# A change to a kernel

A Trainium2 kernel in raw Bass. Each change is traced through the code before it is run; then its result is given, and at the end why.

## The inputs

From the reference program:

~~~python
D_MODEL = 1024
BATCH = 1
SEQ = 256
DEPTH = 2
CHUNK = 64
Q_BLOCK = 2 * CHUNK
N_META = 16
HEAD_DIM = 64
ATT_W = D_MODEL // 2
ATT_HEADS = ATT_W // HEAD_DIM
CONV_W = D_MODEL // 4
CONV_K = 31
POOL_W = D_MODEL // 4
POOL_WINDOWS = (2, 4, 8, 16)
POOL_GROUPS = len(POOL_WINDOWS)
POOL_GROUP_W = POOL_W // POOL_GROUPS
N_BRANCH = 3
IN_W = 3 * ATT_W + ATT_HEADS + 2 * CONV_W + POOL_W + N_BRANCH * D_MODEL
D_FF = ((8 * D_MODEL // 3 + 127) // 128) * 128
N_EXPERTS = 8
TOP_K = 2
D_FF_EXPERT = 7 * D_MODEL // 2
N_DENSE = (DEPTH + 1) // 2
N_MOE = DEPTH // 2
NEG_INF = -1e30
kernel_name = "hybrid_fox_conformer_pool_moe_trunk"
_drawn_inputs = setup_inputs
def setup_inputs(seed: int = 0) -> dict:
    key = jax.random.key(seed)
    ks = iter(jax.random.split(key, 32))
    nrm = lambda shape, s: jax.random.normal(next(ks), shape, jnp.float32) * s
    gain = lambda shape: 1.0 + nrm(shape, 0.02)
    return {
        "x": nrm((BATCH, SEQ, D_MODEL), 1.0),
        "meta": nrm((N_META, D_MODEL), 1.0),
        "norm_mix": gain((DEPTH, D_MODEL)),
        "w_in": nrm((DEPTH, D_MODEL, IN_W), D_MODEL ** -0.5),
        "b_in": nrm((DEPTH, IN_W), 0.02),
        "q_norm": gain((DEPTH, HEAD_DIM)),
        "k_norm": gain((DEPTH, HEAD_DIM)),
        "w_attn_o": nrm((DEPTH, ATT_W, D_MODEL), ATT_W ** -0.5),
        "conv_w": nrm((DEPTH, CONV_K, CONV_W), CONV_K ** -0.5),
        "conv_b": nrm((DEPTH, CONV_W), 0.02),
        "conv_ln_g": gain((DEPTH, CONV_W)),
        "conv_ln_b": nrm((DEPTH, CONV_W), 0.02),
        "w_conv_o": nrm((DEPTH, CONV_W, D_MODEL), CONV_W ** -0.5),
        "pool_w": nrm((DEPTH, POOL_GROUPS, POOL_GROUP_W, POOL_GROUP_W), POOL_GROUP_W ** -0.5),
        "pool_scale": gain((DEPTH, POOL_W)),
        "w_pool_o": nrm((DEPTH, POOL_W, D_MODEL), POOL_W ** -0.5),
        "w_out": nrm((DEPTH, D_MODEL, D_MODEL), D_MODEL ** -0.5),
        "norm_ffn": gain((DEPTH, D_MODEL)),
        "w_ff_gate": nrm((N_DENSE, D_MODEL, D_FF), D_MODEL ** -0.5),
        "w_ff_up": nrm((N_DENSE, D_MODEL, D_FF), D_MODEL ** -0.5),
        "w_ff_down": nrm((N_DENSE, D_FF, D_MODEL), D_FF ** -0.5),
        "w_router": nrm((N_MOE, D_MODEL, N_EXPERTS), D_MODEL ** -0.5),
        "b_router": nrm((N_MOE, N_EXPERTS), 0.01),
        "w_e_gate": nrm((N_MOE, N_EXPERTS, D_MODEL, D_FF_EXPERT), D_MODEL ** -0.5),
        "w_e_up": nrm((N_MOE, N_EXPERTS, D_MODEL, D_FF_EXPERT), D_MODEL ** -0.5),
        "w_e_down": nrm((N_MOE, N_EXPERTS, D_FF_EXPERT, D_MODEL), D_FF_EXPERT ** -0.5),
    }
def setup_inputs(seed=0):
    import zlib
    import numpy as np
    out = dict(_drawn_inputs(seed))
    spreads = {}
    factors = {'q_norm': 4.259,
     'k_norm': 3.847,
     'pool_scale': 2.718,
     'conv_b': 3.209,
     'conv_ln_g': 3.131,
     'conv_ln_b': 4.129,
     'b_router': 2.857}
    for name, (base, spread) in spreads.items():
        noise = np.random.default_rng([zlib.crc32(name.encode()), seed]).standard_normal(out[name].shape)
        drawn = base * np.exp(spread * noise) if base else spread * noise
        out[name] = __import__('jax').numpy.asarray(drawn.astype(out[name].dtype))
    for name, factor in factors.items():
        out[name] = (out[name] * factor).astype(out[name].dtype)
    return out
~~~

## The kernel

This version passes the check below. Parts that the changes do not touch are left out, as marked.

~~~python
from contextlib import ExitStack
import numpy as np
import concourse.bass as bass
from concourse import mybir
# ... lines 5 to 10 stand in the diff
P = 128
BANK = 512
BANKS = 8
def trunk_program(nc, x, meta, norm_mix, w_in, b_in, q_norm, k_norm, w_attn_o, conv_w, conv_b, conv_ln_g,
                  conv_ln_b, w_conv_o, pool_w, pool_scale, w_pool_o, w_out, norm_ffn, w_ff_gate, w_ff_up,
                  w_ff_down, w_router, b_router, w_e_gate, w_e_up, w_e_down, out):
    _, SEQ, D = x.shape
    META = meta.shape[0]
    DEPTH, _, IN_W = w_in.shape
    HD = q_norm.shape[1]
    ATT_W = w_attn_o.shape[1]
    HEADS = ATT_W // HD
    TAPS, CONV_W = conv_w.shape[1:]
    GROUPS, GW = pool_w.shape[1:3]
    POOL_W = GROUPS * GW
    D_FF = w_ff_gate.shape[2]
    EXPERTS, D_FE = w_e_gate.shape[1], w_e_gate.shape[3]
    L = META + SEQ
    assert DEPTH == 2 and SEQ == 2 * P and META == 16 and 2 * HD == P and 2 * GW == P
    KD = D // P
    QT = ATT_W // P
    CT = CONV_W // P
    PT_ = POOL_W // P
    GT = 3 * KD
    FT = D_FF // P
    ET = D_FE // P
# ... lines 37 to 40 left out
    PAD_C = TAPS - 1
    PAD_P = 16
    EPS_RMS, EPS_LN = 1e-6, 1e-5
    NEG = -1e30
# ... lines 45 to 53 stand in the diff
        def cols(w, c0, n):
            return w[:, c0:c0 + n].rearrange("(k p) n -> p k n", p=P), w.shape[0] // P, n
        blocks.append((("conv", l), *cols(w_in[l], COL_CONV, 2 * CONV_W)))
        blocks.append((("pool", l), *cols(w_in[l], COL_POOL, POOL_W)))
        for i, part in enumerate("qkv"):
# ... lines 59 to 66 left out
        if l == 0:
            for i in range(0, FT, 4):
                n = min(4, FT - i) * P
                blocks.append((("ff_gate", i // 4), *cols(w_ff_gate[0], i * P, n)))
                blocks.append((("ff_up", i // 4), *cols(w_ff_up[0], i * P, n)))
            for half in range(2):
                for k in range(0, FT, 8):
# ... lines 74 to 90 stand in the diff
        order.append(("x", kt))
    for l in range(DEPTH):
        order += [("norm", l)] + ([("param", 0), ("param", 1)] if l == 0 else [])
        order += [("conv", l, i) for i in range(2 * CT)] + [("pool", l, i) for i in range(PT_)]
# ... lines 95 to 112 left out
        if l == 0:
            order += [("norm", "ffn")]
            for f in range(FT):
                order += [("ffg", f), ("ffu", f)]
            order += [("ffd", d) for d in range(KD)]
# ... lines 118 to 152 stand in the diff
        vtok = vtok_flat.rearrange("p (j n) -> p j n", j=3)
# ... lines 154 to 178 stand in the diff
        pw = sb("pw", [P, DEPTH, PT_, P])
        wr = sb("wr", [P, KD, EXPERTS])
        wrg = sb("wrg", [P, KD, EXPERTS])
# ... lines 182 to 188 left out
        frow = sb("frow", [HEADS, L])
        qgain = sb("qgain", [P, 2])
# ... lines 191 to 211 stand in the diff
        mx = sb("mx", [P, 2, 8])
        mi = sb("mi", [P, 2, 8], U32)
        mif = sb("mif", [P, 2, 8])
        oh0 = sb("oh0", [P, 2, EXPERTS])
        oh1 = sb("oh1", [P, 2, EXPERTS])
# ... lines 217 to 228 stand in the diff
        zeroed = sem("psum_zeroed")
        pw_zeroed = sem("pool_blocks_zeroed")
# ... lines 231 to 256 left out
        m_ready = sem("mixed_ready")
# ... lines 258 to 266 left out
        routed = sem("routed")
        comb_ready = sem("combine_ready")
# ... lines 269 to 285 stand in the diff
        C_MIX, C_FFN = 0, KD
        C_Q = 2 * KD
        C_K = C_Q + QT
# ... lines 289 to 321 left out
        for half in range(2):
# ... lines 323 to 325 left out
        def wait_used(eng, n):
            name = blocks[n][0]
            if name in down_used_at:
                eng.wait_ge(down_used, down_used_at[name])
# ... lines 330 to 337 stand in the diff
                eng.wait_ge(taken, n - BANKS + 1)
            return psum[n % BANKS]
        def ready_unit(eng, name):
            eng.wait_ge(psum_ready, unit[name] + 1)
            return psum[unit[name] % BANKS]
        def wait_taken(eng, name):
# ... lines 344 to 349 stand in the diff
            return (2, 1, 0) if l == 0 else (2, 1)
        def scored(l, h, n):
            return sum(len(score_tiles(i)) * HEADS for i in range(l)) + len(score_tiles(l)) * h + n
        class Steps:
            def __init__(self, eng, semaphore):
                self.eng, self.semaphore, self.n = eng, semaphore, 0
            def did(self, instruction):
                self.n += 1
                instruction.then_inc(self.semaphore, 1)
                return self.n
            def settle(self, n=None):
                self.eng.wait_ge(self.semaphore, self.n if n is None else n)
        def load_params(eng, l):
# ... lines 363 to 375 left out
            for g in range(GROUPS):
                b = GW * (g % 2)
                eng.dma_start(pw[b:b + GW, l, g // 2, b:b + GW], pool_w[l, g]).then_inc(s_par[l], 16)
        block = ctx.enter_context(nc.Block())
        @block.sync
        def _(sp):
            sp.dma_start(xload, x[0].rearrange("(j p) n -> p j n", p=P)).then_inc(s_x, 16)
            sp.dma_start(mload, meta).then_inc(s_x, 16)
            for n, (name, src, k, cols_) in enumerate(blocks):
                if n >= RING:
                    wait_used(sp, n - RING)
# ... lines 387 to 425 stand in the diff
        @block.gpsimd
        def _(pool):
            steps = Steps(pool, pool_step)
            pool.memset(ident[:, :], 0.0).then_inc(consts, 1)
            pool.memset(ones[:, :], 1.0).then_inc(consts, 1)
            pool.memset(mean_ones[:, :], 1.0 / CONV_W).then_inc(consts, 1)
            pool.memset(tri[:, :, :], 1.0).then_inc(consts, 1)
            pool.memset(upad[:, :, 0:PAD_C], 0.0).then_inc(consts, 1)
            pool.memset(ppad[:, :, 0:PAD_P], 0.0).then_inc(consts, 1)
            pool.iota(iota_i, pattern=[[1, SLOTS]], base=0, channel_multiplier=0).then_inc(consts, 1)
# ... lines 436 to 446 left out
            for l in range(DEPTH):
# ... lines 448 to 460 left out
                for g in range(GROUPS):
                    b, c, w = GW * (g % 2), g // 2, 2 ** (g + 1)
                    total = (psa, psb)[g % 2]
# ... lines 464 to 493 left out
        def _(pe):
# ... lines 495 to 497 left out
            def project(name, w, c0, rhs, kts, t0=0, out_rows=P):
                bank = free_unit(pe, name)
                for kt in range(kts):
                    mm = nc.tensor.matmul(bank[0:out_rows, t0:L], w[:, kt, c0:c0 + P], rhs(kt), start=(kt == 0), stop=(kt == kts - 1))
                mm.then_inc(psum_ready, 1)
            def norm_sum(name, k):
                bank = free_unit(pe, name)
                for kt in range(KD):
                    pe.wait_ge(sq_ready, k * KD + kt + 1)
                    mm = nc.tensor.matmul(bank[:, 0:L], ones[:, :], sq[:, kt, :], start=(kt == 0), stop=(kt == KD - 1))
# ... lines 508 to 511 left out
            for kt in range(KD):
# ... lines 513 to 515 left out
                for j in range(2):
                    tr = nc.tensor.transpose(bank[:, TOK[j + 1][0]:TOK[j + 1][0] + P], xload[:, j, c], ident[:, :])
# ... lines 518 to 523 left out
            for l in range(DEPTH):
# ... lines 525 to 610 left out
                def scores(h):
# ... lines 612 to 615 left out
                    for j in score_tiles(l):
                        a, n = TOK[j]
                        c0, keys = S_COL[j]
                        mm = nc.tensor.matmul(bank[0:n, c0:c0 + keys], qkT[b:b + HD, i, a:a + n], qkT[b:b + HD, QT + i, 0:keys],
# ... lines 620 to 670 left out
                if l == 0:
# ... lines 672 to 680 left out
                    for half in range(2):
                        banks = []
                        for k in range(KB):
# ... lines 684 to 686 left out
                            for d in range(4):
                                if k == 0:
                                    banks.append(free_unit(pe, ("ffd", 4 * half + d)))
                                for kt in range(ks):
# ... lines 691 to 693 left out
                                    mm = nc.tensor.matmul(banks[d][:, 0:L], w[:, kt, d * P:(d + 1) * P], hidden[:, f, :],
# ... lines 695 to 699 left out
            for n in range(4):
                j, half = n // 2, n % 2
                a = TOK[j + 1][0]
                bank = free_unit(pe, ("htok", n))
                for d in range(4):
                    if j == 0:
                        wait_taken(pe, residual(3, 4 * half + d))
                    tr = nc.tensor.transpose(bank[:, d * P:(d + 1) * P], hT[:, 4 * half + d, a:a + P], ident[:, :])
                tr.then_inc(psum_ready, 1)
            bank = free_unit(pe, ("logit",))
            pe.wait_ge(wrg_ready, 1)
            for j in range(2):
                a = TOK[j + 1][0]
                for kt in range(KD):
                    mm = nc.tensor.matmul(bank[:, j * EXPERTS:(j + 1) * EXPERTS], hT[:, kt, a:a + P], wrg[:, kt, :],
                                          start=(kt == 0), stop=(kt == KD - 1))
            mm.then_inc(psum_ready, 1)
# ... lines 717 to 816 stand in the diff
            steps = Steps(act_e, act_step)
            load_params(act_e, 0)
            def root(n):
                wait_taken(act_e, (("norm", 0), ("norm", "ffn"), ("norm", 1))[n])
                a_(rms[:, 0, :], rms[:, 0, :], ACT.Sqrt).then_inc(root_ready, 1)
            def squares(n):
                for kt in range(KD):
                    wait_taken(act_e, residual(n, kt))
                    a_(sq[:, kt, :], hT[:, kt, :], ACT.Square).then_inc(sq_ready, 1)
            for l in range(DEPTH):
# ... lines 827 to 867 left out
                if l == 0:
                    squares(1)
                    root(1)
                    for f in range(FT):
                        bank = ready_unit(act_e, ("ffg", f))
                        if f >= 2:
                            wait_taken(act_e, ("ffu", f - 2))
                        a_(silu[:, f % 2, :], bank[:, 0:L], ACT.Silu).then_inc(silu_ready, 1)
            for j in range(2):
                wait_taken(act_e, ("htok", 2 * j + 1))
                if j > 0:
                    act_e.wait_ge(ss_ready, j)
                a_(tok_sq, hacc[:, j, :], ACT.Square, accum_out=ss[:, j:j + 1]).then_inc(ss_ready, 1)
            act_e.wait_ge(sms_ready, 1)
# ... lines 882 to 896 stand in the diff
            steps = Steps(dve, dve_step)
            freed = [0]
            def frees(name, instruction, count=1):
                assert unit[name] == freed[0], (name, freed[0])
                freed[0] += count
                instruction.then_inc(taken, count)
            v.memset(pw[:, :, :, :].rearrange("p l c n -> p (l c n)"), 0.0).then_inc(pw_zeroed, 1)
            for i in range(BANKS):
                v.memset(psum[i][:, :], 0.0).then_inc(zeroed, 1)
# ... lines 906 to 939 left out
            for l in range(DEPTH):
# ... lines 941 to 948 left out
                last = [0] * CT
# ... lines 950 to 1032 left out
                for h in range(HEADS):
                    bank = ready_unit(dve, ("s", l, h))
                    tiles = score_tiles(l)
# ... lines 1036 to 1052 left out
                    frees(("pt", l, h), v.tensor_copy(pt[:, :], bank[:, 0:3 * P]))
                    bank = ready_unit(dve, ("ptm", l, h))
                    frees(("ptm", l, h), v.tensor_copy(ptm[:, t0:], bank[0:META, t0:L]))
# ... lines 1056 to 1074 left out
            steps.did(v.tensor_tensor(wrg[:, :, :], wr[:, :, :],
                                      par[:, 2 * (DEPTH - 1), C_FFN:C_FFN + KD].unsqueeze(2).broadcast_to([P, KD, EXPERTS]), ALU.mult))
            v.tensor_copy(lg[:, :, :], pos[:, :, 0:8]).then_inc(wrg_ready, 1)
            for n in range(4):
# ... lines 1079 to 1084 stand in the diff
            steps.did(v.reciprocal(srs[:, :], srt[:, :]))
            steps.settle()
            bank = ready_unit(dve, ("logit",))
# ... lines 1088 to 1093 left out
            v.tensor_tensor(gap[:, :], mx[:, :, 1], mx[:, :, 0], ALU.subtract).then_inc(gap_ready, 1)
# ... lines 1095 to 1113 left out
            steps.settle()
            for j in range(2):
                v.scalar_tensor_tensor(comb[:, j, 0:EXPERTS], oh1[:, j, :], pr1[:, j:j + 1], comb[:, j, 0:EXPERTS], ALU.mult, ALU.add)\
# ... lines 1117 to 1163 stand in the diff
def kernel(**inputs):
    import concourse.bacc as bacc
# ... lines 1166 to 1168 left out
    for name in _INS:
        a = np.ascontiguousarray(inputs[name])
        arrays[f"in_{name}"] = a
        args.append(nc.dram_tensor(f"in_{name}", a.shape, mybir.dt.from_np(a.dtype), kind="ExternalInput").ap())
# ... lines 1173 to 1176 left out
~~~

## The check

Each version is built for the chip and then run in the instruction-level simulator with its race detector on. The run must end, and the outputs must be finite and agree with the reference within bounds. A version can fail by a data race, a semaphore race, a deadlock, NaN or inf, wrong values, a read of memory that it has not written, or a refusal by the build. The simulator fills memory that was never written with NaN and refuses most reads of bytes that still belong to an earlier tile. The race detector takes semaphore waits and drains, with what follows from them, as order. Queue order serves between TensorE's matmuls and transposes, except in the row-tile case below; on another engine it does not order a compute instruction's write after an earlier compute instruction's read, whatever the distance. It also counts as data races, when nothing orders them, two engines on one PSUM bank and 32-partition quadrant, reads included; two matmuls from different row tiles of one tiling mode into one bank and quadrant; and two Pool instructions in which different Q7 cores both read or both write the same 16 partitions, the cores being counted from each operand's start partition. A wait on an engine's compute instruction covers its earlier compute instructions. Most reads of SBUF or PSUM bytes last written under another tensor's name are refused, padding included.

## Change 1, to the kernel above

~~~diff
--- before.py
+++ after.py
@@ -5,6 +5,7 @@
 ALU = mybir.AluOpType
 ACT = mybir.ActivationFunctionType
 F32 = mybir.dt.float32
+F32R = mybir.dt.float32r
 I32 = mybir.dt.int32
 U32 = mybir.dt.uint32
 AX_X = mybir.AxisListType.X
@@ -45,9 +46,7 @@
     TOK = [(0, META), (META, P), (META + P, P)]
     S_COL = {2: (0, L), 1: (L, META + P), 0: (L + META + P, META)}
     SW = L + META + P + META
-    WIDTHS = (128, 144, 160, 256)
     SLOTS = SEQ
-    assert WIDTHS[-1] == SLOTS
     BW = 4096
     blocks = []
     for l in range(DEPTH):
@@ -74,17 +73,21 @@
                     n = min(8, FT - k)
                     blocks.append((("ff_down", half, k // 8), *cols(w_ff_down[0][k * P:(k + n) * P, :], half * D // 2, D // 2)))
     RING = 5
-    ERING = 7
     index = {b[0]: n for n, b in enumerate(blocks)}
     NB = len(blocks)
+    HB = BW // 2
+    RAW, SPLIT = 7, 3
     FB = ET // 4
-    EB = 3 * FB
-    assert EB % ERING == 0
-    ESEQ = [("g", 0), ("u", 0)]
-    for i in range(1, FB):
-        ESEQ += [("g", i), ("u", i), ("d", i - 1)]
-    ESEQ.append(("d", FB - 1))
+    ESEQ = []
+    for i in range(FB):
+        ESEQ += [(kind, i, h) for kind in "gu" for h in range(2)]
+        ESEQ += [("d", i - 1, h) for h in range(2)] if i else []
+    ESEQ += [("d", FB - 1, h) for h in range(2)]
+    EB = len(ESEQ)
     epos = {b: n for n, b in enumerate(ESEQ)}
+    assert EB % RAW == 0 and EB % SPLIT == 0
+    MAX_JOBS = EXPERTS + 2 * SEQ // (P + 1)
+    TABLE = MAX_JOBS + 1
     order = []
     GATES_F, GATES_H = 5, GT - 2 * HEADS
     for kt in range(KD):
@@ -118,35 +121,23 @@
     order += [("htok", n) for n in range(4)] + [("logit",), ("pos",)]
     unit = {name: n for n, name in enumerate(order)}
     NU = len(order)
-    U_PG, U_H, U_Y, U_O = 4, 5, 5 + ET, 9 + ET
+    F_PG, F_T, F_O = 2, 3, 3 + FB
+    EF = F_O + 4
+    U_PG, U_H, U_T, U_O = 2, 3, 4, 3 + 2 * FB
     EU = U_O + 4
     ctx = ExitStack()
+    mixers = ExitStack()
     with ctx:
         def sb(name, shape, dt=F32):
             return ctx.enter_context(nc.sbuf_tensor(name, shape, dt))
+        def sbm(name, shape, dt=F32):
+            return mixers.enter_context(nc.sbuf_tensor(name, shape, dt))
         def sem(name):
             return ctx.enter_context(nc.semaphore(name))
         psum = [ctx.enter_context(nc.psum_tensor(f"bank{i}", [P, BANK], F32)) for i in range(BANKS)]
         ring = sb("ring", [P, RING, BW])
-        spare = sb("spare", [P, 2 * BW])
-        gates = spare[:, 0:GT * L].rearrange("p (b d t) -> p b d t", b=3, d=KD)
-        hidden = spare[:, 0:FT * L].rearrange("p (f t) -> p f t", f=FT)
-        xload = spare[:, 0:2 * D].rearrange("p (j n) -> p j n", j=2)
-        mload = spare[0:META, 2 * D:3 * D]
         hT = sb("hT", [P, KD, L])
-        hn = sb("hn", [P, KD, L])
-        qkT = sb("qkT", [P, 2 * QT, L])
-        mT = qkT
         vT = sb("vT", [P, QT, L])
-        fbm = sb("fbm", [P, HEADS, SW])
-        sq = fbm[:, :, 0:L]
-        conv_buf = sb("conv_buf", [P, 4 * CT, L])
-        conv_in = conv_buf[:, 0:2 * CT, :]
-        cy = conv_buf[:, 2 * CT:3 * CT, :]
-        csq = conv_buf[:, 3 * CT:4 * CT, :]
-        upad = sb("upad", [P, CT, PAD_C + L])
-        ppad = sb("ppad", [P, PT_, PAD_P + L])
-        poolo = sb("poolo", [P, PT_, L])
         att_buf = sb("att_buf", [P, QT * L + 3 * ATT_W])
         attT = att_buf[:, 0:QT * L].rearrange("p (i t) -> p i t", i=QT)
         vtok_flat = att_buf[:, QT * L:QT * L + 3 * ATT_W]
@@ -154,25 +145,16 @@
         WP = PT_ * (PAD_P + L)
         psa = vtok_flat[:, 0:WP].rearrange("p (c t) -> p c t", c=PT_)
         psb = vtok_flat[:, WP:2 * WP].rearrange("p (c t) -> p c t", c=PT_)
-        sc = sb("sc", [P, 2, SW])
-        pt = sb("pt", [P, 3 * P])
-        ptm = sb("ptm", [META, L])
-        rms = sb("rms", [P, 2, L])
-        rstd = sb("rstd", [P, 2, L])
-        silu = sb("silu", [P, 2, L])
-        silu_flat = silu[:, :, :].rearrange("p a t -> p (a t)")
         ident = sb("ident", [P, P])
         ones = sb("ones", [P, P])
         mean_ones = sb("mean_ones", [P, P])
         head_ones = sb("head_ones", [P, P])
         tri = sb("tri", [P, 3, L])
         strict = tri[:, 1, META - 1:META - 1 + P]
-        iota_i = rms[:, :, :].rearrange("p a t -> p (a t)")[:, 0:SLOTS].bitcast(I32)
         iota_f = sb("iota_f", [P, SLOTS])
         rcnt = sb("rcnt", [P, PT_, PAD_P])
         NA = 2 * KD + 3 * QT + 2 * CT + PT_ + GT + 3 * CT + PT_ + 2
         NT = TAPS * CT
-        rows = silu_flat[:, 0:2 * DEPTH * P].rearrange("p (r n) -> p r n", n=P)
         par = sb("par", [P, 2 * DEPTH, P])
         bf_bc = sb("bf_bc", [P, DEPTH, HEADS])
         wf = sb("wf", [P, DEPTH, KD, HEADS])
@@ -191,21 +173,8 @@
         nmax = sb("nmax", [P, 2, 3])
         rsum = sb("rsum", [P, 2, 3])
         rinv = sb("rinv", [P, 2, 3])
-        def flat(t):
-            return t[:, :, :].rearrange("p a t -> p (a t)")
-        hacc = att_buf[:, 0:2 * D].rearrange("p (j n) -> p j n", j=2)
-        xs = flat(qkT)[:, 0:2 * D].rearrange("p (j n) -> p j n", j=2)
-        gbc = flat(vT)[:, 0:D]
-        xg = hn[:, :, 0:SLOTS]
-        fbm_flat = flat(fbm)
-        yT = fbm_flat[:, 0:KD * SLOTS].rearrange("p (d s) -> p d s", d=KD)
-        psel = fbm_flat[:, KD * SLOTS:(KD + 2) * SLOTS].rearrange("p (j s) -> p j s", j=2)
-        pgat = fbm_flat[:, (KD + 2) * SLOTS:(KD + 4) * SLOTS].rearrange("p (j s) -> p j s", j=2)
-        ytok = flat(hT)[:, 0:2 * D].rearrange("p (s n) -> p s n", s=2)
-        act = flat(conv_buf)[:, 0:8 * SLOTS].rearrange("p (b f s) -> p b f s", b=2, f=4)
-        pgT = flat(tri)[:, 0:2 * SEQ].rearrange("p (s t) -> p s t", s=2)
-        esilu = silu_flat[:, 0:2 * SLOTS].rearrange("p (b s) -> p b s", b=2)
-        tok_sq = fbm_flat[:, 0:D]
+        job_table = sb("job_table", [P, 2, TABLE], I32)
+        n_jobs = sb("n_jobs", [P, 1], I32)
         small = {n: sb(n, [P, 2]) for n in ("ss", "sms", "srt", "srs", "gap", "pexp", "pden", "pr0", "pr1")}
         ss, sms, srt, srs, gap, pexp, pden, pr0, pr1 = (small[n] for n in small)
         lg = sb("lg", [P, 2, 8])
@@ -217,12 +186,62 @@
         comb = sb("comb", [P, 2, 2 * EXPERTS])
         mask = sb("mask", [P, 2, 2 * EXPERTS])
         pos = sb("pos", [P, 2, 2 * EXPERTS])
-        count = sb("count", [P, EXPERTS], I32)
+        spare = sbm("spare", [P, 2 * BW])
+        gates = spare[:, 0:GT * L].rearrange("p (b d t) -> p b d t", b=3, d=KD)
+        hidden = spare[:, 0:FT * L].rearrange("p (f t) -> p f t", f=FT)
+        xload = spare[:, 0:2 * D].rearrange("p (j n) -> p j n", j=2)
+        mload = spare[0:META, 2 * D:3 * D]
+        hn = sbm("hn", [P, KD, L])
+        qkT = sbm("qkT", [P, 2 * QT, L])
+        mT = qkT
+        fbm = sbm("fbm", [P, HEADS, SW])
+        sq = fbm[:, :, 0:L]
+        conv_buf = sbm("conv_buf", [P, 4 * CT, L])
+        conv_in = conv_buf[:, 0:2 * CT, :]
+        cy = conv_buf[:, 2 * CT:3 * CT, :]
+        csq = conv_buf[:, 3 * CT:4 * CT, :]
+        upad = sbm("upad", [P, CT, PAD_C + L])
+        ppad = sbm("ppad", [P, PT_, PAD_P + L])
+        poolo = sbm("poolo", [P, PT_, L])
+        sc = sbm("sc", [P, 2, SW])
+        pt = sbm("pt", [P, 3 * P])
+        ptm = sbm("ptm", [META, L])
+        rms = sbm("rms", [P, 2, L])
+        rstd = sbm("rstd", [P, 2, L])
+        silu = sbm("silu", [P, 2, L])
+        silu_flat = silu[:, :, :].rearrange("p a t -> p (a t)")
+        iota_i = rms[:, :, :].rearrange("p a t -> p (a t)")[:, 0:SLOTS].bitcast(I32)
+        rows = silu_flat[:, 0:2 * DEPTH * P].rearrange("p (r n) -> p r n", n=P)
+        def flat(t):
+            return t[:, :, :].rearrange("p a t -> p (a t)")
+        hacc = att_buf[:, 0:2 * D].rearrange("p (j n) -> p j n", j=2)
+        gbc = flat(vT)[:, 0:D]
+        raw = flat(ring)[:, 0:RAW * HB].rearrange("p (r n) -> p r n", r=RAW)
+        rest = flat(ring)[:, RAW * HB:RING * BW]
+        xs = rest[:, 0:2 * D].rearrange("p (j n) -> p j n", j=2)
+        hid = rest[:, 2 * D:2 * D + BANK]
+        esilu = rest[:, 2 * D + BANK:2 * D + 3 * BANK].rearrange("p (b n) -> p b n", b=2)
+        ytok = rest[:, 2 * D + 3 * BANK:3 * D + 3 * BANK]
+        psel = rest[:, 3 * D + 3 * BANK:3 * D + 3 * BANK + 2 * P].rearrange("p (j s) -> p j s", j=2)
+        pgat = rest[:, 3 * D + 3 * BANK + 2 * P:3 * D + 3 * BANK + 4 * P].rearrange("p (j s) -> p j s", j=2)
+        tok_sq = ytok
+        pgT = flat(tri)[:, 0:SEQ]
+        mixers.close()
+        cum = sb("cum", [P, 4, 2 * EXPERTS])
+        cmp = sb("cmp", [P, TABLE, EXPERTS])
+        jobf = sb("jobf", [P, 2, TABLE])
+        w_hi = sb("w_hi", [P, SPLIT, HB], F32R)
+        w_lo = sb("w_lo", [P, SPLIT, HB], F32R)
+        xg_hi = sb("xg_hi", [P, D], F32R)
+        xg_lo = sb("xg_lo", [P, D], F32R)
+        act_hi = sb("act_hi", [P, BANK], F32R)
+        act_lo = sb("act_lo", [P, BANK], F32R)
         s_x = sem("x_loaded")
         s_par = [sem(f"params_loaded{l}") for l in range(DEPTH)]
         s_out = sem("out_written")
         s_gbc = sem("ffn_gain_loaded")
-        slot_full = [sem(f"slot_full{i}") for i in range(ERING)]
+        slot_full = [sem(f"slot_full{i}") for i in range(RING)]
+        landed = [sem(f"expert_block_landed{i}") for i in range(RAW)]
         psum_ready = sem("psum_ready")
         taken = sem("units_taken")
         down_used = sem("down_block_used")
@@ -269,17 +288,15 @@
         sel_ready = sem("selection_ready")
         e_full = sem("expert_unit_ready")
         e_taken = sem("expert_units_taken")
-        e_down_used = sem("expert_down_used")
-        e_silu = sem("expert_silu_ready")
-        y_ready = sem("expert_out_ready")
-        yT_ready = sem("expert_out_copied")
+        hi_ready = sem("high_part_ready")
+        lo_ready = sem("low_part_ready")
+        split_used = sem("split_block_used")
+        e_scalar = sem("expert_scalar_step")
         N_PAR = [15 + 4, 15 + 4 + 2]
         def tokens_of(l):
             return 0 if l == 0 else META
-        def eslot(b, k):
-            i = b % ERING
-            flat_slot = ring[:, i, :] if i < RING else spare[:, (i - RING) * BW:(i - RING + 1) * BW]
-            return flat_slot.rearrange("p (k n) -> p k n", k=k)
+        def weight_rows(t, b):
+            return t[:, b % SPLIT, :].rearrange("p (k n) -> p k n", k=2 if ESEQ[b][0] == "d" else 4)
         def block_ap(name):
             _, _, k, n = blocks[index[name]]
             return ring[:, index[name] % RING, 0:k * n].rearrange("p (k n) -> p k n", k=k)
@@ -330,8 +347,6 @@
             else:
                 eng.wait_ge(psum_ready, unit[last_unit[name]] + 1)
         last_in_slot = {s: max(n for n in range(NB) if n % RING == s) for s in range(RING)}
-        used_before = {s: sum(n % RING == s for n in range(NB)) for s in range(RING)}
-        used_before.update({s: 0 for s in range(RING, ERING)})
         def free_unit(eng, name):
             n = unit[name]
             if n >= BANKS:
@@ -344,6 +359,14 @@
             eng.wait_ge(taken, unit[name] + 1)
         def wait_etaken(eng, e, u):
             eng.wait_ge(e_taken, e * EU + (u + 2))
+        def wait_split_used(eng, job, b):
+            eng.wait_ge(split_used, job * EB + (b + 1 + SPLIT))
+        A_X, A_Y = 0, 2 + 2 * FB
+        A_SILU = [2] + [2 * i + 1 for i in range(1, FB)]
+        A_TURN = [2 * i + 4 for i in range(FB - 1)] + [1 + 2 * FB]
+        EA = A_Y + 2
+        def wait_scalar(eng, job, n):
+            eng.wait_ge(e_scalar, job * EA + (n + 1))
         def residual(n, kt):
             return (("x", kt), ("out", 0, kt), ("ffd", kt), ("out", 1, kt))[n]
         def score_tiles(l):
@@ -387,39 +410,34 @@
                 dst = ring[:, n % RING, 0:k * cols_].rearrange("p (k n) -> p k n", k=k)
                 sp.dma_start(dst, src).then_inc(slot_full[n % RING], 16)
             def expert_block(e, b):
-                kind, i = ESEQ[b]
+                kind, i, h = ESEQ[b]
                 if kind == "d":
-                    src = w_e_down[0][bass.ds(e, 1), i * BANK:(i + 1) * BANK, :].rearrange("a (k p) n -> p (a k) n", p=P)
+                    r = (2 * i + h) * 2 * P
+                    src = w_e_down[0][bass.ds(e, 1), r:r + 2 * P, :].rearrange("a (k p) n -> p (a k) n", p=P)
                 else:
-                    w = w_e_gate if kind == "g" else w_e_up
-                    src = w[0][bass.ds(e, 1), :, i * BANK:(i + 1) * BANK].rearrange("a (k p) n -> p (a k) n", p=P)
-                sp.dma_start(eslot(b, 4 if kind == "d" else KD), src).then_inc(slot_full[b % ERING], 16)
-            def wait_expert_block(e, b):
-                kind, i = ESEQ[b]
-                if kind == "d" and i == FB - 1:
-                    sp.wait_ge(y_ready, e * 4 + 4)
-                elif kind == "d":
-                    sp.wait_ge(e_down_used, e * (FB - 1) + (i + 1))
-                else:
-                    sp.wait_ge(e_full, e * EU + (U_H + 4 * i + 4))
-            for b in range(ERING):
-                if b < RING:
-                    wait_used(sp, last_in_slot[b])
-                else:
-                    sp.wait_ge(m_ready, DEPTH * KD)
+                    w, r = (w_e_gate if kind == "g" else w_e_up), h * D // 2
+                    src = w[0][bass.ds(e, 1), r:r + D // 2, i * BANK:(i + 1) * BANK].rearrange("a (k p) n -> p (a k) n", p=P)
+                dst = raw[:, b % RAW, :].rearrange("p (k n) -> p k n", k=2 if kind == "d" else 4)
+                sp.dma_start(dst, src).then_inc(landed[b % RAW], 16)
+            for b in range(RAW):
+                wait_used(sp, last_in_slot[b // 2])
                 expert_block(0, b)
-            with sp.Fori(0, EXPERTS - 1) as e:
-                for b in range(ERING, EB):
-                    wait_expert_block(e, b - ERING)
+            sp.wait_ge(routed, 3)
+            jobs = sp.value_load(n_jobs[0:1, 0:1], min_val=EXPERTS, max_val=MAX_JOBS)
+            with sp.Fori(0, jobs - 1) as job:
+                e = sp.value_load(job_table[0:1, 0, bass.ds(job, 1)], min_val=0, max_val=EXPERTS - 1)
+                for b in range(RAW, EB):
+                    sp.wait_ge(lo_ready, job * EB + (b - RAW + 1))
                     expert_block(e, b)
-                for b in range(ERING):
-                    wait_expert_block(e, b + EB - ERING)
-                    expert_block(e + 1, b)
-            for b in range(ERING, EB):
-                wait_expert_block(EXPERTS - 1, b - ERING)
+                e1 = sp.value_load(job_table[0:1, 0, bass.ds(job + 1, 1)], min_val=0, max_val=EXPERTS - 1)
+                for b in range(RAW):
+                    sp.wait_ge(lo_ready, job * EB + (b + EB - RAW + 1))
+                    expert_block(e1, b)
+            for b in range(RAW, EB):
+                sp.wait_ge(lo_ready, (jobs - 1) * EB + (b - RAW + 1))
                 expert_block(EXPERTS - 1, b)
             for n, (j, half) in enumerate((j, half) for j in range(2) for half in range(2)):
-                wait_etaken(sp, EXPERTS - 1, U_O + n)
+                wait_etaken(sp, jobs - 1, U_O + n)
                 sp.dma_start(out[0, j * P:(j + 1) * P, half * BANK:(half + 1) * BANK],
                              hacc[:, j, half * BANK:(half + 1) * BANK]).then_inc(s_out, 16)
             sp.wait_ge(s_out, 4 * 16)
@@ -717,100 +735,82 @@
             bank = free_unit(pe, ("pos",))
             pe.wait_ge(mask_ready, 2)
             for c, terms in enumerate((((strict, 0),), ((ones[:, :], 0), (strict, 1)), ((ones[:, :], 0), (ones[:, :], 1)))):
+                if c == 2:
+                    mm.then_inc(split_used, SPLIT)
                 for n, (lhs, j) in enumerate(terms):
                     mm = nc.tensor.matmul(bank[:, c * EXPERTS:(c + 1) * EXPERTS], lhs, mask[:, j, 0:EXPERTS],
                                           start=(n == 0), stop=(n == len(terms) - 1))
             mm.then_inc(psum_ready, 1)
-            pe.wait_ge(routed, 2)
+            pe.wait_ge(routed, 3)
             pe.wait_ge(xs_ready, 1)
             pe.wait_ge(taken, NU)
-            def expert(e, width):
-                def unit_bank(u):
-                    if u < 4:
-                        if u == 0:
-                            wait_etaken(pe, e, -1)
-                    else:
-                        wait_etaken(pe, e, u - 4)
-                    return psum[u % 4]
-                def landed(b):
-                    pe.wait_ge(slot_full[b % ERING], e * (16 * (EB // ERING)) + 16 * (used_before[b % ERING] + b // ERING + 1))
-                pe.wait_ge(sel_ready, e * 4 + 4)
-                for u in range(4):
-                    bank = unit_bank(u)
-                    for d in range(2):
-                        kt = 2 * u + d
+            jobs = pe.value_load(n_jobs[0:1, 0:1], min_val=EXPERTS, max_val=MAX_JOBS)
+            def split_matmuls(bank, terms, w_h, w_l, first, last):
+                n, total = 0, 3 * len(terms)
+                for which in range(2):
+                    for x_h, x_l, k, c in terms:
+                        for lhs in ((x_h, x_l), (x_h,))[which]:
+                            w = (w_h, w_l)[which]
+                            mm = nc.tensor.matmul(bank[:, :], lhs, w[:, k, c:c + BANK], start=(first and n == 0), stop=(last and n == total - 1))
+                            n += 1
+                return mm
+            with pe.Fori(0, jobs) as job:
+                def block_split(b):
+                    pe.wait_ge(lo_ready, job * EB + (b + 1))
+                pe.wait_ge(sel_ready, job * 4 + 4)
+                wait_etaken(pe, job, -1)
+                for u in range(2):
+                    bank = psum[4 + u]
+                    for d in range(4):
+                        kt = 4 * u + d
                         for j in range(2):
-                            mm = nc.tensor.matmul(bank[:, d * SLOTS:d * SLOTS + width], xs[:, j, kt * P:(kt + 1) * P],
-                                                  psel[:, j, 0:width], start=(j == 0), stop=(j == 1))
+                            mm = nc.tensor.matmul(bank[:, d * P:(d + 1) * P], xs[:, j, kt * P:(kt + 1) * P],
+                                                  psel[:, j, :], start=(j == 0), stop=(j == 1))
                     mm.then_inc(e_full, 1)
-                bank = unit_bank(U_PG)
-                tiles = [(s, min(P, width - s * P)) for s in range(-(-width // P))]
-                for s, n in tiles:
-                    for j in range(2):
-                        tr = nc.tensor.transpose(bank[0:n, s * SEQ + j * P:s * SEQ + (j + 1) * P], pgat[:, j, s * P:s * P + n], ident[:, :])
+                for j in range(2):
+                    tr = nc.tensor.transpose(psum[3][:, j * P:(j + 1) * P], pgat[:, j, :], ident[:, :])
                 tr.then_inc(e_full, 1)
+                def product(kind, i, bank):
+                    for h in range(2):
+                        b = epos[kind, i, h]
+                        block_split(b)
+                        terms = [(xg_hi[:, k * P:(k + 1) * P], xg_lo[:, k * P:(k + 1) * P], k - 4 * h, 0) for k in range(4 * h, 4 * h + 4)]
+                        split_matmuls(bank, terms, weight_rows(w_hi, b), weight_rows(w_lo, b), h == 0, h == 1).then_inc(split_used, 1)
+                def turn(i):
+                    wait_etaken(pe, job, U_H + 2 * i)
+                    for f in range(4):
+                        tr = nc.tensor.transpose(psum[3][:, f * P:(f + 1) * P], hid[:, f * P:(f + 1) * P], ident[:, :])
+                    tr.then_inc(e_full, 1)
                 def down(i):
-                    b = epos["d", i]
-                    landed(b)
-                    w = eslot(b, 4)
-                    for d in range(KD):
-                        for f in range(4):
-                            if d == 0:
-                                wait_etaken(pe, e, U_H + 4 * i + f)
-                            mm = nc.tensor.matmul(psum[4 + d // 2][:, d % 2 * SLOTS:d % 2 * SLOTS + width],
-                                                  w[:, f, d * P:(d + 1) * P], act[:, i % 2, f, 0:width],
-                                                  start=(i == 0 and f == 0 and d % 2 == 0), stop=(i == FB - 1 and f == 3),
-                                                  skip_group_check=True)
-                        if i == FB - 1 and d % 2 == 1 and d < KD - 1:
-                            mm.then_inc(y_ready, 1)
-                    mm.then_inc(y_ready if i == FB - 1 else e_down_used, 1)
+                    wait_etaken(pe, job, U_T + 2 * i)
+                    for h in range(2):
+                        b = epos["d", i, h]
+                        block_split(b)
+                        for half in range(2):
+                            terms = [(act_hi[:, f * P:(f + 1) * P], act_lo[:, f * P:(f + 1) * P], f - 2 * h, half * BANK)
+                                     for f in range(2 * h, 2 * h + 2)]
+                            mm = split_matmuls(psum[6 + half], terms, weight_rows(w_hi, b), weight_rows(w_lo, b),
+                                               i == 0 and h == 0, i == FB - 1 and h == 1)
+                        mm.then_inc(split_used, 1)
+                wait_etaken(pe, job, 1)
                 for i in range(FB):
-                    bg, bu = epos["g", i], epos["u", i]
-                    landed(bg)
-                    landed(bu)
-                    for f in range(4):
-                        bank = unit_bank(U_H + 4 * i + f)
-                        for col, b in ((0, bg), (SLOTS, bu)):
-                            w = eslot(b, KD)
-                            for kt in range(KD):
-                                if i == 0 and f == 0 and col == 0:
-                                    wait_etaken(pe, e, kt // 2)
-                                mm = nc.tensor.matmul(bank[:, col:col + width], w[:, kt, f * P:(f + 1) * P], xg[:, kt, 0:width],
-                                                      start=(kt == 0), stop=(kt == KD - 1))
-                        mm.then_inc(e_full, 1)
+                    product("g", i, psum[i % 2])
+                    if i > 0:
+                        turn(i - 1)
+                    product("u", i, psum[2])
                     if i > 0:
                         down(i - 1)
+                turn(FB - 1)
                 down(FB - 1)
-                units = [(s, half) for s, n in tiles for half in range(2)]
-                for u, (s, half) in enumerate(units):
-                    n = tiles[s][1]
-                    bank = unit_bank(U_Y + u)
-                    for d in range(4):
-                        if s == 0:
-                            pe.wait_ge(yT_ready, e * 4 + (2 * half + d // 2 + 1))
-                        tr = nc.tensor.transpose(bank[0:n, d * P:(d + 1) * P], yT[:, 4 * half + d, s * P:s * P + n], ident[:, :])
-                    tr.then_inc(e_full, 1 if u < len(units) - 1 else 5 - len(units))
+                wait_etaken(pe, job, U_PG)
                 for u in range(4):
                     j, half = u // 2, u % 2
-                    bank = unit_bank(U_O + u)
                     if u < 2:
-                        wait_etaken(pe, e, U_Y + 2 * (len(tiles) - 1) + half)
-                    for s, n in tiles:
-                        mm = nc.tensor.matmul(bank[:, 0:BANK], pgT[0:n, s, j * P:(j + 1) * P], ytok[0:n, s, half * BANK:(half + 1) * BANK],
-                                              start=(s == 0), stop=(s == len(tiles) - 1))
-                    mm.then_inc(e_full, 1)
-            def by_width(e, tokens, widths):
-                if len(widths) == 1:
-                    expert(e, widths[0])
-                    return
-                with pe.If(tokens <= widths[0]):
-                    expert(e, widths[0])
-                with pe.Else():
-                    by_width(e, tokens, widths[1:])
-                    pe.nop()
-            with pe.Fori(0, EXPERTS) as e:
-                tokens = pe.value_load(count[0:1, bass.ds(e, 1)], min_val=0, max_val=SLOTS)
-                by_width(e, tokens, WIDTHS)
+                        wait_scalar(pe, job, A_Y + half)
+                    else:
+                        wait_etaken(pe, job, U_O + u - 2)
+                    nc.tensor.matmul(psum[4 + u % 2][:, :], pgT[:, j * P:(j + 1) * P], ytok[:, half * BANK:(half + 1) * BANK],
+                                     start=True, stop=True).then_inc(e_full, 1)
         @block.scalar
         def _(act_e):
             a_ = nc.scalar.activation
@@ -882,15 +882,33 @@
             a_(srt[:, :], sms[:, :], ACT.Sqrt).then_inc(srt_ready, 1)
             act_e.wait_ge(gap_ready, 1)
             a_(pexp[:, :], gap[:, :], ACT.Exp).then_inc(pexp_ready, 1)
-            with act_e.Fori(0, EXPERTS) as e:
-                for f in range(ET):
-                    act_e.wait_ge(e_full, e * EU + (U_H + f + 1))
-                    if f >= 2:
-                        wait_etaken(act_e, e, U_H + f - 2)
-                    a_(esilu[:, f % 2, :], psum[(U_H + f) % 4][:, 0:SLOTS], ACT.Silu).then_inc(e_silu, 1)
-                for n in range(4):
-                    act_e.wait_ge(y_ready, e * 4 + (n + 1))
-                    a_(yT[:, 2 * n:2 * n + 2, :], psum[4 + n][:, :].rearrange("p (d s) -> p d s", d=2), ACT.Copy).then_inc(yT_ready, 1)
+            act_e.wait_ge(routed, 3)
+            jobs = act_e.value_load(n_jobs[0:1, 0:1], min_val=EXPERTS, max_val=MAX_JOBS)
+            with act_e.Fori(0, jobs) as job:
+                split = [0]
+                def high_parts(upto):
+                    for b in range(split[0], min(upto + 1, EB)):
+                        act_e.wait_ge(landed[b % RAW], job * (16 * (EB // RAW)) + 16 * (b // RAW + 1))
+                        wait_split_used(act_e, job, b - SPLIT)
+                        a_(w_hi[:, b % SPLIT, :], raw[:, b % RAW, :], ACT.Copy).then_inc(hi_ready, 1)
+                        split[0] = b + 1
+                high_parts(1)
+                for u in range(2):
+                    act_e.wait_ge(e_full, job * EF + (u + 1))
+                    a_(xg_hi[:, u * BANK:(u + 1) * BANK], psum[4 + u][:, :], ACT.Copy).then_inc(e_scalar, 1)
+                for i in range(FB + 1):
+                    if i < FB:
+                        end = epos["g", i, 1]
+                        high_parts(end + 2)
+                        wait_split_used(act_e, job, end)
+                        a_(esilu[:, i % 2, :], psum[i % 2][:, :], ACT.Silu).then_inc(e_scalar, 1)
+                    if i > 0:
+                        act_e.wait_ge(e_full, job * EF + (F_T + i))
+                        a_(act_hi[:, :], psum[3][:, :], ACT.Copy).then_inc(e_scalar, 1)
+                high_parts(EB)
+                for half in range(2):
+                    wait_split_used(act_e, job, EB - 1)
+                    a_(ytok[:, half * BANK:(half + 1) * BANK], psum[6 + half][:, :], ACT.Copy).then_inc(e_scalar, 1)
         @block.vector
         def _(dve):
             v = nc.vector
@@ -1079,6 +1097,8 @@
                 j, half = n // 2, n % 2
                 bank = ready_unit(dve, ("htok", n))
                 frees(("htok", n), v.tensor_copy(hacc[:, j, half * BANK:(half + 1) * BANK], bank[:, :]))
+            for t in (cum, jobf):
+                steps.did(v.memset(t[:, :, :], 0.0))
             dve.wait_ge(ss_ready, 2)
             v.tensor_scalar(sms[:, :], ss[:, :], 1.0 / D, EPS_RMS, ALU.mult, ALU.add).then_inc(sms_ready, 1)
             dve.wait_ge(srt_ready, 1)
@@ -1117,47 +1137,73 @@
                  .then_inc(comb_ready, 1)
             bank = ready_unit(dve, ("pos",))
             v.tensor_copy(pos[:, :, 0:EXPERTS], bank[:, 0:2 * EXPERTS].rearrange("p (j e) -> p j e", j=2)).then_inc(routed, 1)
-            v.tensor_copy(count[:, :], bank[:, 2 * EXPERTS:3 * EXPERTS]).then_inc(routed, 1)
+            steps.did(v.tensor_scalar(cum[:, 0, EXPERTS:], bank[:, 2 * EXPERTS:3 * EXPERTS], float(P), 1.0, ALU.is_gt, ALU.add))
+            for n in range(3):
+                steps.settle()
+                steps.did(v.tensor_tensor(cum[:, n + 1, EXPERTS:], cum[:, n, EXPERTS:], cum[:, n, EXPERTS - 2 ** n:2 * EXPERTS - 2 ** n], ALU.add))
+            steps.settle()
+            v.tensor_copy(n_jobs[:, :], cum[:, 3, 2 * EXPERTS - 1:]).then_inc(routed, 1)
+            steps.did(v.tensor_tensor(cmp[:, :, :], iota_f[:, 0:TABLE].unsqueeze(2).broadcast_to([P, TABLE, EXPERTS]),
+                                      cum[:, 3, EXPERTS:].unsqueeze(1).broadcast_to([P, TABLE, EXPERTS]), ALU.is_ge))
+            steps.settle()
+            steps.did(v.tensor_reduce(jobf[:, 0, :], cmp[:, :, :], AX_X, ALU.add))
+            steps.settle()
+            steps.did(v.tensor_tensor(jobf[:, 1, 1:], jobf[:, 0, 1:], jobf[:, 0, 0:TABLE - 1], ALU.is_equal))
+            steps.settle()
+            v.tensor_copy(job_table[:, :, :], jobf[:, :, :]).then_inc(routed, 1)
             dve.wait_ge(s_gbc, 16)
             for j in range(2):
                 ins = v.scalar_tensor_tensor(xs[:, j, :], hacc[:, j, :], srs[:, j:j + 1], gbc, ALU.mult, ALU.mult)
                 if j == 0:
                     ins.then_inc(xs_ready, 1)
             frees(("pos",), ins)
-            dve.wait_ge(routed, 2)
+            dve.wait_ge(routed, 3)
             dve.wait_ge(comb_ready, 2)
             assert freed[0] == NU
-            def select(e):
+            def select(e, part):
                 for dst, src in ((psel, mask), (pgat, comb)):
                     for j in range(2):
-                        v.tensor_scalar(dst[:, j, :], iota_f[:, :], pos[:, j, bass.ds(e, 1)], src[:, j, bass.ds(e, 1)],
+                        v.tensor_scalar(dst[:, j, :], iota_f[:, bass.ds(part * P, P)], pos[:, j, bass.ds(e, 1)], src[:, j, bass.ds(e, 1)],
                                         ALU.is_equal, ALU.mult).then_inc(sel_ready, 1)
-            select(0)
+            select(0, 0)
             v.tensor_copy(lg[:, :, :], pos[:, :, 0:8]).then_inc(e_taken, 1)
-            with dve.Fori(0, EXPERTS) as e:
-                def unit_ready(u):
-                    dve.wait_ge(e_full, e * EU + (u + 1))
-                    return psum[u % 4]
+            jobs = dve.value_load(n_jobs[0:1, 0:1], min_val=EXPERTS, max_val=MAX_JOBS)
+            with dve.Fori(0, jobs) as job:
+                split = [0]
+                def low_parts(upto):
+                    for b in range(split[0], min(upto + 1, EB)):
+                        dve.wait_ge(hi_ready, job * EB + (b + 1))
+                        v.tensor_tensor(w_lo[:, b % SPLIT, :], raw[:, b % RAW, :], w_hi[:, b % SPLIT, :].bitcast(F32),
+                                        ALU.subtract).then_inc(lo_ready, 1)
+                        split[0] = b + 1
+                def unit_ready(n):
+                    dve.wait_ge(e_full, job * EF + (n + 1))
+                low_parts(0)
+                for u in range(2):
+                    wait_scalar(dve, job, A_X + u)
+                    c = slice(u * BANK, (u + 1) * BANK)
+                    v.tensor_tensor(xg_lo[:, c], psum[4 + u][:, :], xg_hi[:, c].bitcast(F32), ALU.subtract).then_inc(e_taken, 1)
+                unit_ready(F_PG)
+                v.tensor_copy(pgT, psum[3][:, 0:SEQ]).then_inc(e_taken, 1)
+                for i in range(FB + 1):
+                    if i > 0:
+                        if i < FB:
+                            low_parts(epos["g", i, 1] + 2)
+                        wait_scalar(dve, job, A_TURN[i - 1])
+                        v.tensor_tensor(act_lo[:, :], psum[3][:, :], act_hi[:, :].bitcast(F32), ALU.subtract).then_inc(e_taken, 1)
+                    if i < FB:
+                        end = epos["u", i, 1]
+                        low_parts(end + 2)
+                        wait_split_used(dve, job, end)
+                        wait_scalar(dve, job, A_SILU[i])
+                        v.tensor_tensor(hid, psum[2][:, :], esilu[:, i % 2, :], ALU.mult).then_inc(e_taken, 1)
+                e = dve.value_load(job_table[0:1, 0, bass.ds(job + 1, 1)], min_val=0, max_val=EXPERTS)
+                part = dve.value_load(job_table[0:1, 1, bass.ds(job + 1, 1)], min_val=0, max_val=1)
+                select(e, part)
                 for u in range(4):
-                    bank = unit_ready(u)
-                    v.tensor_copy(xg[:, 2 * u:2 * u + 2, :], bank[:, :].rearrange("p (d s) -> p d s", d=2)).then_inc(e_taken, 1)
-                bank = unit_ready(U_PG)
-                v.tensor_copy(pgT[:, :, :], bank[:, :].rearrange("p (s t) -> p s t", s=2)).then_inc(e_taken, 1)
-                for f in range(ET):
-                    if f % 4 == 0 and f >= 8:
-                        dve.wait_ge(e_down_used, e * (FB - 1) + (f // 4 - 1))
-                    bank = unit_ready(U_H + f)
-                    dve.wait_ge(e_silu, e * ET + (f + 1))
-                    v.tensor_tensor(act[:, f // 4 % 2, f % 4, :], bank[:, SLOTS:2 * SLOTS], esilu[:, f % 2, :], ALU.mult).then_inc(e_taken, 1)
-                    if f == ET - 8:
-                        select(e + 1)
-                for u in range(4):
-                    bank = unit_ready(U_Y + u)
-                    v.tensor_copy(ytok[:, u // 2, u % 2 * BANK:(u % 2 + 1) * BANK], bank[:, :]).then_inc(e_taken, 1)
-                for u in range(4):
-                    bank = unit_ready(U_O + u)
+                    unit_ready(F_O + u)
                     h = hacc[:, u // 2, u % 2 * BANK:(u % 2 + 1) * BANK]
-                    v.tensor_tensor(h, bank[:, :], h, ALU.add).then_inc(e_taken, 1)
+                    v.tensor_tensor(h, psum[4 + u % 2][:, :], h, ALU.add).then_inc(e_taken, 1)
 _INS = ["x", "meta", "norm_mix", "w_in", "b_in", "q_norm", "k_norm", "w_attn_o", "conv_w", "conv_b", "conv_ln_g",
         "conv_ln_b", "w_conv_o", "pool_w", "pool_scale", "w_pool_o", "w_out", "norm_ffn", "w_ff_gate", "w_ff_up",
         "w_ff_down", "w_router", "b_router", "w_e_gate", "w_e_up", "w_e_down"]
~~~

### Trace

1. The diff in order.
- F32R is added; WIDTHS and ERING go. HB=2048, RAW=7, SPLIT=3, a new half-block ESEQ, MAX_JOBS and TABLE.
- New unit numbers (F_*, U_*). A `mixers` stack holds spare, hn, qkT, fbm, conv_buf and others, and is closed before cum, cmp, jobf, w_hi/w_lo, xg_hi/xg_lo and act_hi/act_lo.
- raw, xs, hid, esilu, ytok, psel and pgat become views of ring.
- Semaphores landed, hi_ready, lo_ready, split_used and e_scalar are new.
- SP loads half blocks per job. PE runs split matmuls over banks 0 to 7. ACT makes high parts, silu, act_hi and ytok. DVE builds the job table and makes low parts, hid and act_lo.

2. Constants. D_FE=3584, so ET=28 and FB=7. ESEQ for i=0 gives g 0,1 and u 2,3. For i>=1 the base is 4+6(i-1): g at base and +1, u at +2 and +3, d(i-1) at +4 and +5. For i=6 the base is 34: g 34,35; u 36,37; d5 38,39. Then d6 is 40,41. EB=42, divisible by 7 and by 3. F_T=3, F_O=10, EF=14; U_H=3, U_T=4, U_O=17, EU=21; EA=18.

3. Job table. At most 512//129=3 experts pass 128 slots, so there are at most 11 jobs and TABLE=12. `cum[:, 0, EXPERTS:]` gets 1 or 2, and shifts by 1, 2 and 4 over zeroed columns form the prefix sum, each after `steps.settle()`. The is_ge sum gives the expert of job t, and equality with t-1 gives part. jobf[1,0] is 0 from the memset. `routed` reaches 3 only after the table copy, and SP, PE and ACT wait for 3. At the last job, index job+1 is at most 11, inside the table. This closes.

4. Could new tensors in the freed region overwrite live mixer data? cum starts where spare did, and its memset follows the htok copies. Those wait for PE transposes that follow the layer-1 output matmuls and so their m inputs; the order the old code took from m_ready is the same one. w_hi is written by ACT only after routed 3, and every new tensor is written under its own name before it is read. The ring views other than `raw` start at column 14336, in slots 3 and 4. Their writers follow htok, after the last PE use of those slots. rest holds 6144 columns and 5120 are used. No fault appears in the printed lines.

5. Raw ring. SP fills raw slot b%7, and landed counts 6 fills per job: `job * (16 * (EB // RAW))` is 96 per job. A refill waits for the low part of b-7, which itself waited for the high part. Only one DMA is in flight per semaphore. This closes.

6. split_used starts with +3 from the c==1 matmul. For b=3, `wait_split_used(act_e, job, b - SPLIT)` asks for 4, which is block 0 used. Job 1, b=0 asks for 43, which is block 39 used. DVE writes w_lo behind hi_ready, so it inherits that order.

7. Counts of e_scalar: xg 0,1; silu0 2; silu1 3; turn0 4; silu6 13; turn5 14; turn6 15; ytok 16,17. They agree with A_SILU, A_TURN and A_Y. For e_taken: xg_lo 0,1; pgT 2; hid(i) 3+2i; act_lo(i) 4+2i; outputs 17 to 20. Both sequences match.

8. Banks. psum[3] is read by ACT and then by DVE behind A_TURN; the next turn waits for hid(i), which follows act_lo(i-1). psum[2] is rewritten only after turn(i-1) waited for hid(i-1). psum[6] and psum[7] are read behind block 41 used. Every reader pair has a wait between.

9. Do the split look-aheads always make progress? First trips, job 0. ACT does `high_parts(1)`, xg, then `high_parts(3)`; block 3 needs block 0 used, and PE has lo 0 and xg_lo. silu0 waits for block 1. Then `high_parts(7)` needs block 4 used. DVE `low_parts(5)` supplies 4 and 5 as ACT makes them, then hid(0). PE does turn(0), and ACT does act_hi(0). The first trips run.

10. Middle trip, ACT i=2: end=11, `high_parts(13)`. Blocks 8 and 9 are made when 5 and 6 are used. Block 11 needs block 8 used, that is down(0), which needs act_lo(0), issued by DVE before `low_parts(9)`. Block 13 needs block 10 used, whose low part comes with DVE `low_parts(13)` at i=2. Here d0 (8,9) is split by ACT at the start of trip i=2, before the wait for turn(1). So a down pair always depends on the next trip's high_parts.

11. Last trips. ACT i=6: end = epos["g",6,1] = 35, so `high_parts(end + 2)` covers blocks through 37. It then does silu6 and act_hi(5). hi_ready is 38.

12. ACT i=7: `if i < FB` is false, so no high part is made. `act_e.wait_ge(e_full, job * EF + (F_T + i))` asks for 10 in job 0. PE has posted 2+1 and turns 0 to 5, which is 9. The tenth is turn(6).

13. What does PE need to reach turn(6)? Its i=6 trip is product g, `turn(i - 1)`, product u, `down(i - 1)`. down(5) begins with block 38: `pe.wait_ge(lo_ready, job * EB + (b + 1))`, so lo_ready must be 39. `turn(FB - 1)` comes only after it.

14. Could DVE give lo_ready 39? At i=6 its end is 37 and it calls `low_parts(39)`. Block 38 waits for hi_ready>=39, and hi_ready stands at 38. DVE stops there, before hid(6), which turn(6) also needs through `wait_etaken(pe, job, U_H + 2 * i)`.

15. Is there another producer of high part 38? Only `high_parts(EB)`, which stands after ACT's loop and so behind the wait of step 12. The closed cycle is: ACT waits for PE's turn(6); PE waits for DVE's low part 38; DVE waits for ACT's high part 38. No timing alters it.

16. New operands: a PSUM input to ACT and one PSUM input per DVE instruction match the Trainium skill's PSUM page. The fp32r tiles are written as F32R by ACT and DVE, and both operands of each split matmul are F32R. No build refusal follows from the printed lines.

17. Weighing. Addresses, counts and bank order hold, and no earlier failure is visible. The cycle of steps 12 to 15 is certain in job 0 on every schedule, so the run should stop near the end of the first job with hi_ready 38 and e_full 9. The forecast is a deadlock.

Verdict before the run: it deadlocks (chance of passing: 3 in 100).

### Result

The version deadlocked.

~~~text
DeadlockException: Deadlock detected!
simulate(): machine quiescent with 31 timeline(s) still parked — deadlock:
  core 0 I-3954: parked on SemWait { wait: SyncWait { sync_type: semaphore, id: 164, ant_name: Some("low_part_ready"), wait_mode: sem_ge_reg, wait_value: None, wait_reg: Some("PE_tmp_3951") }, receive_overhead_ns: 29 }
  core 0 I-471: parked on SemWait { wait: SyncWait { sync_type: semaphore, id: 164, ant_name: Some("low_part_ready"), wait_mode: sem_ge_reg, wait_value: None, wait_reg: Some("SP_tmp_468") }, receive_overhead_ns: 0 }
  core 0 I-4723: parked on SemWait { wait: SyncWait { sync_type: semaphore, id: 161, ant_name: Some("expert_unit_ready"), wait_mode: sem_ge_reg, wait_value: None, wait_reg: Some("Activation_tmp_4720") }, receive_overhead_ns: 8 }
  core 0 I-6249: parked on SemW
~~~

## Trying a fix

Steps 12 to 15 found the cycle. The first three parked waits, on `low_part_ready` by PE and SP and on `expert_unit_ready` by ACT, fit it; the message is cut before DVE's line. High parts 38 and 39 must precede turn(6). DVE also never makes low parts 40 and 41.

~~~diff
--- before.py
+++ after.py
@@ -903,8 +903,9 @@
                         wait_split_used(act_e, job, end)
                         a_(esilu[:, i % 2, :], psum[i % 2][:, :], ACT.Silu).then_inc(e_scalar, 1)
+                    else:
+                        high_parts(EB)
                     if i > 0:
                         act_e.wait_ge(e_full, job * EF + (F_T + i))
                         a_(act_hi[:, :], psum[3][:, :], ACT.Copy).then_inc(e_scalar, 1)
-                high_parts(EB)
                 for half in range(2):
                     wait_split_used(act_e, job, EB - 1)
@@ -1198,4 +1199,5 @@
                         wait_scalar(dve, job, A_SILU[i])
                         v.tensor_tensor(hid, psum[2][:, :], esilu[:, i % 2, :], ALU.mult).then_inc(e_taken, 1)
+                low_parts(EB)
                 e = dve.value_load(job_table[0:1, 0, bass.ds(job + 1, 1)], min_val=0, max_val=EXPERTS)
                 part = dve.value_load(job_table[0:1, 1, bass.ds(job + 1, 1)], min_val=0, max_val=1)
~~~

Blocks 38 to 41 now get high parts once 35 to 38 are used; block 38 needs only act_lo(5) and its own low part, so no new cycle forms. `low_parts(EB)` follows act_lo(6) and brings `lo_ready` to 42 per job, which down(6) and SP's refills need. Counts of the other semaphores do not change. The risk is whatever the first job hid: split accuracy, later jobs and races. A pass is likely. Chance of passing: 83 in 100.

The patched version ran through, but was refused by a rule of the check.

~~~text
negative_wait: it waits on a semaphore against a negative constant, or a register that may be negative, for which a chip waits for ever: leave such a wait out: ['SP_tmp_500', 'SP_tmp_504', 'SP_tmp_508', 'SP_tmp_512', 'SP_tmp_516', 'SP_tmp_520', 'SP_tmp_524', 'SP_tmp_528', 'SP_tmp_532', 'SP_tmp_536', 'SP_tmp_540', 'SP_tmp_544', 'SP_tmp_548', 'SP_tmp_552', 'SP
~~~

### A second try, on top of the first

The run shows the deadlock gone: the patched version ran through, and a rule on waits that the deadlock hid now refuses it. The names begin with `SP_tmp`, in steps of four; the message is cut, so their exact lines are inferred. Only SP's tail forms waits with a subtraction, `(jobs - 1) * EB + (b - RAW + 1)` and `wait_etaken(sp, jobs - 1, U_O + n)`. If the bound given to `value_load` is not counted, `jobs` of 0 makes the first -41 to -7 and the second -2 and -1 for n of 0 and 1. A repair has to use loop indices or constants. Starting `lo_ready` at RAW lets one loop over all jobs wait for `job * EB + (b + 1)`, never negative; PE adds RAW. A final increment of `routed` replaces the output wait.

~~~diff
--- before.py
+++ after.py
@@ -422,21 +422,13 @@
             for b in range(RAW):
                 wait_used(sp, last_in_slot[b // 2])
-                expert_block(0, b)
             sp.wait_ge(routed, 3)
             jobs = sp.value_load(n_jobs[0:1, 0:1], min_val=EXPERTS, max_val=MAX_JOBS)
-            with sp.Fori(0, jobs - 1) as job:
+            with sp.Fori(0, jobs) as job:
                 e = sp.value_load(job_table[0:1, 0, bass.ds(job, 1)], min_val=0, max_val=EXPERTS - 1)
-                for b in range(RAW, EB):
-                    sp.wait_ge(lo_ready, job * EB + (b - RAW + 1))
+                for b in range(EB):
+                    sp.wait_ge(lo_ready, job * EB + (b + 1))
                     expert_block(e, b)
-                e1 = sp.value_load(job_table[0:1, 0, bass.ds(job + 1, 1)], min_val=0, max_val=EXPERTS - 1)
-                for b in range(RAW):
-                    sp.wait_ge(lo_ready, job * EB + (b + EB - RAW + 1))
-                    expert_block(e1, b)
-            for b in range(RAW, EB):
-                sp.wait_ge(lo_ready, (jobs - 1) * EB + (b - RAW + 1))
-                expert_block(EXPERTS - 1, b)
+            sp.wait_ge(routed, 4)
             for n, (j, half) in enumerate((j, half) for j in range(2) for half in range(2)):
-                wait_etaken(sp, jobs - 1, U_O + n)
                 sp.dma_start(out[0, j * P:(j + 1) * P, half * BANK:(half + 1) * BANK],
                              hacc[:, j, half * BANK:(half + 1) * BANK]).then_inc(s_out, 16)
@@ -757,5 +749,5 @@
             with pe.Fori(0, jobs) as job:
                 def block_split(b):
-                    pe.wait_ge(lo_ready, job * EB + (b + 1))
+                    pe.wait_ge(lo_ready, job * EB + (b + 1 + RAW))
                 pe.wait_ge(sel_ready, job * 4 + 4)
                 wait_etaken(pe, job, -1)
@@ -1168,5 +1160,6 @@
                                         ALU.is_equal, ALU.mult).then_inc(sel_ready, 1)
             select(0, 0)
-            v.tensor_copy(lg[:, :, :], pos[:, :, 0:8]).then_inc(e_taken, 1)
+            v.tensor_copy(lg[:, 0, :], pos[:, 0, 0:8]).then_inc(e_taken, 1)
+            v.tensor_copy(lg[:, 1, :], pos[:, 1, 0:8]).then_inc(lo_ready, RAW)
             jobs = dve.value_load(n_jobs[0:1, 0:1], min_val=EXPERTS, max_val=MAX_JOBS)
             with dve.Fori(0, jobs) as job:
@@ -1207,4 +1200,5 @@
                     h = hacc[:, u // 2, u % 2 * BANK:(u % 2 + 1) * BANK]
                     v.tensor_tensor(h, psum[4 + u % 2][:, :], h, ALU.add).then_inc(e_taken, 1)
+            v.tensor_copy(lg[:, :, :], pos[:, :, 0:8]).then_inc(routed, 1)
 _INS = ["x", "meta", "norm_mix", "w_in", "b_in", "q_norm", "k_norm", "w_attn_o", "conv_w", "conv_b", "conv_ln_g",
         "conv_ln_b", "w_conv_o", "pool_w", "pool_scale", "w_pool_o", "w_out", "norm_ffn", "w_ff_gate", "w_ff_up",
~~~

No SP wait now subtracts from a loaded value. Block b of job waits for the low part seven blocks earlier, as before, and the first seven pass on the initial RAW. `landed` still gains 96 per job. The fourth `routed` increment follows every output addition in DVE's queue. New risks are the shifted `lo_ready` base, both of whose waiters are printed, and the extra copy into `lg`. The earlier run went through, so a pass is likely. Chance of passing: 82 in 100.

The patched version passed the check.

The run confirms that the patched version passes; it was not run on a chip. `high_parts(EB)` and `low_parts(EB)` cure the deadlock. "Only SP's tail forms waits with a subtraction" is too wide: `job * EB + (b - RAW + 1)` subtracts too, but only build-time constants; only the tail's waits use `jobs - 1`. "A repair has to use loop indices or constants" is too strict: any wait value that cannot be negative for any value that the check allows the register meets the rule. The deadlock message is cut inside its fourth line, which may be DVE's. The patch gives up the first seven loads before `routed` 3 and starting the first three outputs before the last addition. The hunks were not tested alone.

## Why change 1 failed

The deciding rule comes from the code: work made for another engine must precede any wait that only this work can lead to, and every block, the last ones included, needs both its high part and its low part made. Before the change PE read the loaded blocks directly, so no high or low part stood between a load and its matmul.

The first try's run ended, which bears the deadlock's cause out. It was then refused by a second rule: a wait must not be against a register that may be negative. In the failing version `value_load` gives `jobs` a minimum of EXPERTS, which is 8, so the values of the tail are positive. That the rule does not count this minimum is an inference that fits the pass. On that reading the second try cures no fault that a chip would meet with these counts; it makes the waits provably non-negative for the check, and the first try is what removes the hang.

A chip would hang in the failing version too, since the Trainium skill's page on debugging hangs names unsatisfiable semaphore waits as a cause.

The trace in hindsight. The cause was reached, and steps 11 to 15 decided it.

The trace missed that DVE's last call is `low_parts(39)`, so step 17's claim that the counts hold is false: DVE's calls cover 40 low parts per job, while SP's refills wait for `lo_ready` up to 42 in job 0. Step 5's "This closes" fails for the same reason. Step 1 is wrong on the banks: the split matmuls write banks 0, 1, 2, 6 and 7, while bank 3 takes transposes and banks 4 and 5 take the selection and output matmuls. The trace also did not ask whether a wait such as `(jobs - 1) * EB + (b - RAW + 1)` can be shown to be non-negative, which the check refused once the run ended.

Step 4 rested partly on left-out lines. The patched version leaves that layout and the operands of step 16 alone, and it passes, which supports both steps for the checker only. It moved the first seven raw loads behind `routed` 3, so its pass says nothing of their earlier place.

To carry over. When a change splits work ahead across engines under look-ahead bounds, run the last trip and check that each helper reaches the final block, and reaches it before the wait whose producer needs that block. Where a wait value depends on a count loaded at run time, see that it cannot be negative for any value that the check allows the register; building it from loop indices and constants is one way.
